# A change to a kernel

A Trainium2 kernel in Tile. Each change is traced through the code before it is run; then its result is given, and at the end why.

## The reference

~~~python
import numpy as np
def setup_inputs():
    batch, c, h, w = (16, 64, 64, 64)
    window_size = 8
    stride = 4
    return {'x': np.random.randn(batch, c, h, w).astype(np.float32), 'window_size': window_size, 'stride': stride}
def reference(x: np.ndarray, window_size: int, stride: int) -> np.ndarray:
    batch, c, h, w = x.shape
    n_h = (h - window_size) // stride + 1
    n_w = (w - window_size) // stride + 1
    result = np.zeros((batch, n_h, n_w, c, window_size, window_size), dtype=np.float32)
    for i in range(n_h):
        for j in range(n_w):
            h_start = i * stride
            w_start = j * stride
            result[:, i, j] = x[:, :, h_start:h_start + window_size, w_start:w_start + window_size].copy()
    return result
import numpy as _np_drawn
_drawn = setup_inputs
def setup_inputs():
    _np_drawn.random.seed(192896458)
    return _drawn()
~~~

## The kernel

This version passes the check below.

~~~python
from contextlib import ExitStack
import concourse.bass as bass
import concourse.tile as tile
from concourse import bass_utils, mybir
from concourse._compat import with_exitstack
@with_exitstack
def kernel_body(
    ctx: ExitStack,
    tc: tile.TileContext,
    x: bass.AP,
    window_size: int,
    stride: int,
    out: bass.AP,
):
    nc = tc.nc
    P = nc.NUM_PARTITIONS
    B, C, H, W = x.shape
    Bo, NH, NW, Co, WSo, WSo2 = out.shape
    WS = int(window_size)
    ST = int(stride)
    assert Bo == B and Co == C and WSo == WS and WSo2 == WS
    f32 = mybir.dt.float32
    i32 = mybir.dt.int32
    ALU = mybir.AluOpType
    CH = 2
    HQ = P // (B * CH)
    CL = C // CH
    RB = H // HQ
    NSLOT = RB // ST
    NWIN = NH * NW
    CFREE = C * WS * WS
    HP = P // CH
    YB = 8
    NY = B // YB
    QP = YB * HQ
    assert HQ == 4 and WS == 2 * ST and QP == 32 and NSLOT == 4
    lpool = ctx.enter_context(tc.tile_pool(name="lpool", bufs=1))
    ipool = ctx.enter_context(tc.tile_pool(name="ipool", bufs=1))
    gpool = ctx.enter_context(tc.tile_pool(name="gpool", bufs=1))
    PAD = W // 2
    Lt = lpool.tile([P, CL, RB * W + PAD], f32)
    L = Lt[:, :, 0 : RB * W].rearrange("p c (r w) -> p c r w", r=RB)
    x_v = x.rearrange("(y b) (ch cl) (hq r) w -> ch y hq b cl (r w)", y=NY, ch=CH, hq=HQ)
    SMALL, SPLIT = 2, 6
    def load(eng, ch, y, q, c0, c1):
        p0 = ch * HP + y * QP + q
        eng.dma_start(out=L[p0 : p0 + QP - HQ + 1 : HQ, c0:c1, :, :], in_=x_v[ch, y, q, :, c0:c1, :])
    def itile(name):
        return ipool.tile([P, 1], i32, name=name)
    pi, tb, tq, tc_, te, tu, idx, idx_y, idx_lo, idx_hi = (
        itile(n) for n in ("pi", "tb", "tq", "tc", "te", "tu", "idx", "idx_y", "idx_lo", "idx_hi")
    )
    LF = 3 * CFREE // 2
    NR = NW * CFREE // LF
    assert NR * LF == NW * CFREE
    FAR = float(2 * B * NWIN)
    nc.gpsimd.iota(pi[:, :], pattern=[[0, 1]], base=0, channel_multiplier=1)
    def bits(d, shift, mask):
        nc.vector.tensor_scalar(out=d[:, :], in0=pi[:, :], scalar1=shift, scalar2=mask, op0=ALU.logical_shift_right, op1=ALU.bitwise_and)
    def mul(d, a, m):
        nc.vector.tensor_scalar(out=d[:, :], in0=a[:, :], scalar1=float(m), scalar2=None, op0=ALU.mult)
    def tt(d, a, b, op):
        nc.vector.tensor_tensor(out=d[:, :], in0=a[:, :], in1=b[:, :], op=op)
    def line_of(d, a, mult, add):
        nc.vector.tensor_scalar(out=d[:, :], in0=a[:, :], scalar1=float(mult), scalar2=float(add), op0=ALU.mult, op1=ALU.add)
    def far(d, a, value):
        nc.vector.tensor_scalar(out=d[:, :], in0=a[:, :], scalar1=float(value), scalar2=FAR, op0=ALU.is_equal, op1=ALU.mult)
    bits(tb, 2, B - 1)
    nc.vector.tensor_scalar(out=tq[:, :], in0=pi[:, :], scalar1=2, scalar2=NSLOT * (HQ - 1), op0=ALU.logical_shift_left, op1=ALU.bitwise_and)
    bits(tc_, 6, 1)
    bits(te, 0, HP + HQ - 1)
    mul(tb, tb, NH)
    tt(tb, tb, tq, ALU.add)
    tt(tu, tb, tc_, ALU.add)
    mul(idx, tu, NR)
    bits(tq, 5, 1)
    mul(tq, tq, 1 - YB * NWIN)
    mul(tu, tu, NW)
    tt(idx_y, tu, tq, ALU.add)
    far(tb, te, HP + HQ - 1)
    tt(idx_hi, idx, tb, ALU.add)
    far(te, te, HQ - 1)
    line_of(tc_, tc_, -2 * NR, NR)
    tt(te, te, tc_, ALU.add)
    tt(idx_lo, idx, te, ALU.add)
    NG = 3
    TC = CFREE // (RB * W)
    FC = (8, 7)
    CP = RB * W + PAD
    GG = gpool.tile([P, NG * LF], f32)
    assert sum(FC) * CP <= NG * LF
    S = [GG[:, ch * FC[0] * CP : (ch * FC[0] + FC[ch]) * CP].rearrange("p (c f) -> p c f", c=FC[ch])[:, :, 0 : RB * W].rearrange("p c (r w) -> p c r w", r=RB) for ch in range(CH)]
    x_b = x.rearrange("b (ch cl) (hq r) w -> ch hq b cl (r w)", ch=CH, hq=HQ)
    for q in range(HQ):
        for ch in range(CH):
            s = S[ch][QP + q : QP + q + (B - 1) * HQ + 1 : HQ]
            (nc.scalar, nc.sync)[ch].dma_start(out=s, in_=x_b[ch, q, :, 0 : FC[ch], :])
    for y in range(NY):
        for q in range(HQ):
            mid = (FC[0] + CL) // 2
            for c0, c1 in [(FC[0] + SMALL, mid), (mid, CL)] if y * HQ + q < SPLIT else [(FC[0] + SMALL, CL)]:
                load(nc.sync, 0, y, q, c0, c1)
            load(nc.gpsimd, 0, y, q, FC[0], FC[0] + SMALL)
            load(nc.gpsimd, 1, y, q, FC[1], CL)
    PC = TC // 2
    moves = [(y, ch, c) for y in range(NY) for ch in range(CH) for c in range(0, FC[ch], PC)]
    for n, (y, ch, c) in enumerate(moves):
        e = min(c + PC, FC[ch])
        f = slice(QP + y * QP, QP + (y + 1) * QP)
        d = slice(ch * HP + y * QP, ch * HP + (y + 1) * QP)
        copy = nc.vector.tensor_copy if n % 3 else nc.scalar.copy
        tc.keep_in_program_order(copy(out=L[d, c:e, :, :], in_=S[ch][f, c:e]))
    o_v = out.rearrange("b i j c r w -> (b i j) (c r w)")
    o_l = out.rearrange("b i j c r w -> (b i j c r w)").rearrange("(n f) -> n f", f=LF)
    nxt = [min(p + 1, 31) for p in range(32)]
    same = list(range(32))
    act, dve = nc.scalar.copy, nc.vector.tensor_copy
    def shf(out, in_, mask=same):
        nc.vector.stream_shuffle(out=out, in_=in_, mask=mask)
    def free(st):
        tc.declare_no_dep(st.ins, group="stores", reason="each store writes rows of its own")
        tc.add_to_no_dep_group("stores", st.ins)
    def scatter(g, ix, rows, first):
        f = rows.shape[1]
        st = nc.gpsimd.indirect_dma_start(
            out=rows,
            out_offset=bass.IndirectOffsetOnAxis(ap=ix[:, 0:1], axis=0),
            in_=g,
            in_offset=None,
            element_offset=first * f,
            bounds_check=rows.shape[0] - 1,
            oob_is_err=False,
        )
        free(st)
    EARLY = 3
    at = 0
    def tile_():
        nonlocal at
        at += 1
        if at <= EARLY:
            return GG[:, (at - 1) * CFREE : at * CFREE]
        n = (at - EARLY - 2) % NG
        return GG[:, n * LF : (n + 1) * LF]
    def halves(g, n):
        return g[:, 0 : n * CFREE // 2].rearrange("p (n c r w) -> p n c r w", n=n, c=CL, r=WS)
    def part(y, j):
        t = tile_()[:, 0:CFREE]
        g = halves(t, CH)
        order = [(d, ch) for ch in range(CH) for d in range(P // QP)]
        for n, (d, ch) in enumerate(order):
            s, dj = d // NY, d % NY
            cols = slice((j + dj) * ST, (j + dj) * ST + WS)
            f = (ch * NY + y) * QP
            tc.keep_in_program_order(
                (act if n % 3 == 0 else dve)(
                    out=g[d * QP : (d + 1) * QP, ch],
                    in_=L[f : f + QP, :, s * ST : s * ST + WS, cols],
                )
            )
        scatter(t, idx_y, o_v, j + y * YB * NWIN)
    def line(k):
        j, ch = 3 * k // CH, 3 * k % CH
        return (j, ch, slice(0, 3, 2), 2), (j + ch, 1 - ch, slice(1, 2), 1)
    def windows(f, c, r, j, m):
        v = L[f, c, r, j * ST : j * ST + WS]
        return bass.AP(tensor=v.tensor, offset=v.offset, ap=[v.ap[0], [ST, m], *v.ap[1:]])
    every = slice(0, CL)
    crossed = 0
    def plain(k):
        t = tile_()
        g = halves(t, 3)
        for half in range(CH):
            for j, ch, n, m in line(k):
                f = slice(ch * HP, (ch + 1) * HP)
                d = slice(half * HP, (half + 1) * HP)
                copy = (shf if m == 1 else act) if half == 0 else (dve if m == 2 else act)
                copy(out=g[d, n], in_=windows(f, every, slice(half * ST, half * ST + WS), j, m))
        scatter(t, idx, o_l, k)
    def cross(k):
        nonlocal crossed
        t = tile_()
        g = halves(t, 3)
        turn = 1 - crossed % 2
        crossed += 1
        lo, hi = slice(turn * HP, (turn + 1) * HP), slice((1 - turn) * HP, (2 - turn) * HP)
        s = NSLOT - 2
        for j, ch, n, m in line(k):
            f = slice(ch * HP, (ch + 1) * HP)
            act(out=g[lo, n], in_=windows(f, every, slice(s * ST, s * ST + WS), j, m))
            shf(out=g[hi, n, :, ST:WS], in_=windows(f, every, slice(0, ST), j, m), mask=nxt)
        for j, ch, n, m in line(k):
            f = slice(ch * HP, (ch + 1) * HP)
            dve(out=g[hi, n, :, 0:ST], in_=windows(f, every, slice((s + 1) * ST, RB), j, m))
        scatter(t, (idx_hi, idx_lo)[turn], o_l, s * NR + k)
    for n in range(EARLY):
        part(0, 2 * n)
    ready = 2 * EARLY * CFREE // LF
    for n in range(EARLY):
        plain(ready + n)
        part(1, 2 * n)
    rest = list(range(ready + EARLY, NR - 1))
    per = NR // len(rest)
    for n, k in enumerate(rest):
        plain(k)
        for m in range(n * per, (n + 1) * per):
            cross(m)
    ACT_C = 12
    o_e = out.rearrange("b i j c r w -> b i (j c r w)")
    for s in range(2):
        t = tile_()
        g = halves(t, 3)
        for j, ch, n, m in line(NR - 1):
            for y in range(NY):
                d = slice(QP + y * QP, QP + (y + 1) * QP)
                f = slice(ch * HP + y * QP, ch * HP + (y + 1) * QP)
                for c0, c1, copy in ((0, ACT_C, act), (ACT_C, CL, dve)):
                    copy(out=g[d, n, c0:c1], in_=windows(f, slice(c0, c1), slice(s * ST, s * ST + WS), j, m))
        free(nc.sync.dma_start(out=o_e[:, s : s + (HQ - 1) * NSLOT + 1 : NSLOT, (NR - 1) * LF : NR * LF], in_=t[QP : QP + HP]))
_INS = ['x', 'window_size', 'stride']
_OUTS = [((16, 15, 15, 64, 8, 8), 'float32')]
_NUMBERS = {'window_size': 8, 'stride': 4}
def kernel(**inputs):
    import numpy as _np
    import concourse.bacc as _bacc
    import concourse.tile as _tile
    from concourse import mybir as _mybir
    from concourse.bass_utils import run_bass_kernel_spmd as _run
    nc = _bacc.Bacc("TRN2", target_bir_lowering=False, num_devices=1)
    arrays, args = {}, []
    for name in _INS:
        if name in _NUMBERS:
            args.append(_NUMBERS[name])
            continue
        a = _np.ascontiguousarray(inputs[name])
        if a.dtype.kind in "iu":
            a = a.astype(_np.int64)
        arrays[f"in_{name}_dram"] = a
        args.append(nc.dram_tensor(f"in_{name}_dram", a.shape, _mybir.dt.from_np(a.dtype), kind="ExternalInput").ap())
    for i, (shape, dtype) in enumerate(_OUTS):
        dt = _mybir.dt.from_np(_np.dtype(dtype))
        args.append(nc.dram_tensor(f"out_{i}_dram", shape, dt, kind="ExternalOutput").ap())
    with _tile.TileContext(nc) as tc:
        kernel_body(tc, *args)
    r = _run(nc, [arrays], core_ids=[0])
    got = tuple(r.results[0][f"out_{i}_dram"] for i in range(len(_OUTS)))
    return got[0]
~~~

## The check

Each version is built for the chip and then run in the instruction-level simulator with its race detector on. The run must end, and the outputs must be finite and agree with the reference within bounds. A version can fail by a data race, a semaphore race, a deadlock, NaN or inf, wrong values, a read of memory that it has not written, or a refusal by the build. The simulator fills memory that was never written with NaN and refuses most reads of bytes that still belong to an earlier tile. Tile gives a tile its slot at its first write; tiles of one tag take their slots in the order in which the code first writes them, while other ready work may be reordered; a deadlock over slots is found when the kernel is built.

## Change 1, to the kernel above

~~~diff
--- before.py
+++ after.py
@@ -47,13 +47,17 @@
         eng.dma_start(out=L[p0 : p0 + QP - HQ + 1 : HQ, c0:c1, :, :], in_=x_v[ch, y, q, :, c0:c1, :])
     def itile(name):
         return ipool.tile([P, 1], i32, name=name)
-    pi, tb, tq, tc_, te, tu, idx, idx_y, idx_lo, idx_hi = (
-        itile(n) for n in ("pi", "tb", "tq", "tc", "te", "tu", "idx", "idx_y", "idx_lo", "idx_hi")
+    pi, tb, tq, tc_, te, tu, tz, idx, idx_y, idx_lo, idx_hi, idx_z = (
+        itile(n) for n in ("pi", "tb", "tq", "tc", "te", "tu", "tz", "idx", "idx_y", "idx_lo", "idx_hi", "idx_z")
     )
     LF = 3 * CFREE // 2
     NR = NW * CFREE // LF
     assert NR * LF == NW * CFREE
     FAR = float(2 * B * NWIN)
+    ZC = 12
+    ZF = ZC * WS * WS
+    NZ = NW * CFREE // ZF
+    assert NZ * ZF == NW * CFREE
     nc.gpsimd.iota(pi[:, :], pattern=[[0, 1]], base=0, channel_multiplier=1)
     def bits(d, shift, mask):
         nc.vector.tensor_scalar(out=d[:, :], in0=pi[:, :], scalar1=shift, scalar2=mask, op0=ALU.logical_shift_right, op1=ALU.bitwise_and)
@@ -73,6 +77,9 @@
     tt(tb, tb, tq, ALU.add)
     tt(tu, tb, tc_, ALU.add)
     mul(idx, tu, NR)
+    mul(idx_z, tu, NZ)
+    line_of(tz, tc_, -2 * B * NH * NZ, 2 * B * NH * NZ)
+    tt(idx_z, idx_z, tz, ALU.add)
     bits(tq, 5, 1)
     mul(tq, tq, 1 - YB * NWIN)
     mul(tu, tu, NW)
@@ -88,6 +95,7 @@
     FC = (8, 7)
     CP = RB * W + PAD
     GG = gpool.tile([P, NG * LF], f32)
+    Z = gpool.tile([P, ZF], f32)
     assert sum(FC) * CP <= NG * LF
     S = [GG[:, ch * FC[0] * CP : (ch * FC[0] + FC[ch]) * CP].rearrange("p (c f) -> p c f", c=FC[ch])[:, :, 0 : RB * W].rearrange("p c (r w) -> p c r w", r=RB) for ch in range(CH)]
     x_b = x.rearrange("b (ch cl) (hq r) w -> ch hq b cl (r w)", ch=CH, hq=HQ)
@@ -112,6 +120,7 @@
         tc.keep_in_program_order(copy(out=L[d, c:e, :, :], in_=S[ch][f, c:e]))
     o_v = out.rearrange("b i j c r w -> (b i j) (c r w)")
     o_l = out.rearrange("b i j c r w -> (b i j c r w)").rearrange("(n f) -> n f", f=LF)
+    o_z = out.rearrange("b i j c r w -> (b i j c r w)").rearrange("(n f) -> n f", f=ZF)
     nxt = [min(p + 1, 31) for p in range(32)]
     same = list(range(32))
     act, dve = nc.scalar.copy, nc.vector.tensor_copy
@@ -176,6 +185,9 @@
                 copy = (shf if m == 1 else act) if half == 0 else (dve if m == 2 else act)
                 copy(out=g[d, n], in_=windows(f, every, slice(half * ST, half * ST + WS), j, m))
         scatter(t, idx, o_l, k)
+    def ends():
+        act(out=Z[HP:P, :].rearrange("p (c r w) -> p c r w", c=ZC, r=WS), in_=L[HP:P, CL - ZC : CL, ST : ST + WS, (NW - 1) * ST : (NW - 1) * ST + WS])
+        scatter(Z, idx_z, o_z, NZ - 1)
     def cross(k):
         nonlocal crossed
         t = tile_()
@@ -204,18 +216,21 @@
         plain(k)
         for m in range(n * per, (n + 1) * per):
             cross(m)
+        if n == 0:
+            ends()
     ACT_C = 12
     o_e = out.rearrange("b i j c r w -> b i (j c r w)")
     for s in range(2):
         t = tile_()
         g = halves(t, 3)
+        e = LF - ZF if s == 1 else LF
         for j, ch, n, m in line(NR - 1):
             for y in range(NY):
                 d = slice(QP + y * QP, QP + (y + 1) * QP)
                 f = slice(ch * HP + y * QP, ch * HP + (y + 1) * QP)
                 for c0, c1, copy in ((0, ACT_C, act), (ACT_C, CL, dve)):
                     copy(out=g[d, n, c0:c1], in_=windows(f, slice(c0, c1), slice(s * ST, s * ST + WS), j, m))
-        free(nc.sync.dma_start(out=o_e[:, s : s + (HQ - 1) * NSLOT + 1 : NSLOT, (NR - 1) * LF : NR * LF], in_=t[QP : QP + HP]))
+        free(nc.sync.dma_start(out=o_e[:, s : s + (HQ - 1) * NSLOT + 1 : NSLOT, (NR - 1) * LF : (NR - 1) * LF + e], in_=t[QP : QP + HP, 0:e]))
 _INS = ['x', 'window_size', 'stride']
 _OUTS = [((16, 15, 15, 64, 8, 8), 'float32')]
 _NUMBERS = {'window_size': 8, 'stride': 4}
~~~

### Trace

1. The hunks, in order.
- Two new int32 `[P, 1]` tiles, `tz` and `idx_z`, in `ipool`.
- Constants: `ZC = 12`, `ZF = 768`, `NZ = 15*4096/768 = 80`; the assert holds, 80*768 = 61440.
- Three VectorE instructions build `idx_z` from `tu` and `tc_`.
- A new tile `Z = gpool.tile([P, ZF], f32)`, 3072 bytes per partition, with its own tag.
- A new view `o_z` of `out`, rows of 768 elements, 240*80 = 19200 rows.
- `ends()`: one ScalarE copy into `Z[HP:P]`, one scatter of `Z`.
- `ends()` is called once, at `n == 0` of the `rest` loop.
- The last store for `s == 1` is cut to `e = 6144 - 768 = 5376` elements.

2. Space. `Lt`: 32*(1024+32)*4 = 135168 bytes. `GG`: 3*6144*4 = 73728. `Z`: 3072. These sum to 211968. The index tiles hold 4 bytes per partition each; at a padding of 32 bytes per partition, twelve take 384, for 212352 in all. The Trainium skill, page "SBUF — State Buffer", gives about 208 KiB usable after the descriptor scratch, which is about 212,800 bytes. The margin is about 500 bytes. Were each index tile padded to 128 bytes per partition, the total would be 213504, over by about 700. The passing code cannot settle this: it totals 208896 + 1280 = 210176 at the larger padding and fits either way. A padding of 32×128 B is 4096 bytes, 32 on each of 128 partitions, which gives the smaller sum. On that reading the build fits, narrowly.

3. The index. Partition p has bits ch(6), y(5), b low(4..2), q(1..0). `bits(tb, 2, B - 1)` gives b in 0..15, `tq = (p << 2) & 12 = 4q`, and `tc_` is bit 6. So `tu = 15b + 4q + tc_`. Is `tu` still unscaled when `mul(idx_z, tu, NZ)` reads it? `mul(tu, tu, NW)` comes after the new lines, and Tile orders that write after the read. Is `tc_` still 0 or 1? `line_of(tc_, tc_, -2 * NR, NR)` is later too. Then `tz = 38400 - 38400*tc_`, since 2*16*15*80 = 38400.
- p = 0: `idx_z = 0 + 38400`, above `bounds_check` = 19199, so skipped.
- p = 63: b = 15, q = 3, `tu` = 237, index 18960 + 38400 = 57360, skipped.
- p = 64: `tu` = 1, index 80.
- p = 127: `tu` = 238, index 19040; with `first = 79` the row is 19119, inside 19200.
All values are below 2^24, so fp32 arithmetic is exact. The 64 live indices are distinct.

4. The destination. Row `tu*80 + 79` is the last 768 elements of output row (b, i = 4q+1). Those are window j = 14, channels 52..63. The final loop with `s == 1` writes `o_e[:, 1:14:4]`, that is i = 1, 5, 9, 13, from column 9*6144 = 55296 for 5376 elements, up to 60672. The scatter covers 60672..61440. The two meet exactly, with no gap and no overlap. For `s == 0`, `e = LF` and the store is as before. The source `t[QP : QP + HP, 0:e]` has 64 partitions, matching 16*4 rows.

5. The values copied. `L[HP:P, CL - ZC : CL, ST : ST + WS, 56:64]` takes ch = 1, local channels 20..31, which are global channels 52..63. Rows 4..11 of block q are image rows 16q+4 to 16q+11, the window of i = 4q+1, whose start is 4i = 16q+4. Columns 56..63 are window j = 14. The shape [64, 12, 8, 8] equals the output view. Both operands are SBUF fp32 from partition 64, legal for ScalarE. These bytes are written by `load(nc.gpsimd, 1, y, q, FC[1], CL)`, channels 7..31, for every y and q, and Tile orders the read after them. The live half holds the right data.

6. Does any other store hit the same rows unordered? `free(st)` puts the scatter into the no-dependency group. In the `rest` loop `ready = 6*4096//6144 = 4`, `rest = [7, 8]`, `per = 5`. `plain` writes lines 4..8 only of rows with slots 0 and 1. `cross` writes all ten lines of slots 2 and 3. `part` writes windows 0..5. Line 9 of slot 1 belongs to the final store and to `ends()` alone, split as in step 4. No DRAM overlap arises.

7. Neighbours. On ScalarE the new copy stands between the `act` of `cross(4)` and those of `plain(8)`; it touches no `GG` bytes. `ends()` does not call `tile_()`, so `at` and the rotation over `NG = 3` are unchanged, and so is `crossed`. `Z` has one slot, one writer and one reader, so no slot wait can form a cycle. No block is removed. The shorter last store leaves 768 written elements of `t` unread, which harms nothing.

8. Who writes the bytes that the scatter reads? The call is `scatter(Z, idx_z, o_z, NZ - 1)`, and inside it `in_=g` is all of `Z`, partitions 0..127, paired with `ix[:, 0:1]` over 128 partitions. The only write to `Z` is `act(out=Z[HP:P, :]...)`, partitions 64..127. No memset or other line writes `Z[0:64]`. The older scatters differ: `plain` fills both halves through `for half in range(CH)`, `cross` fills `lo` and `hi`, and `part` fills all four `d` blocks, so even their skipped rows come from written bytes. Here the source pattern names 64 partitions × 3072 bytes that nothing ever wrote.

9. Does the skip save the read? Step 3 shows that exactly partitions 0..63 carry indices out of bounds, and `oob_is_err=False` drops their writes, so no NaN reaches `out`. Whether a skipped row also skips its source read, the Trainium skill does not say. The printed operand is the whole tile, and no line narrows it to `Z[HP:P]`. By the lines alone the instruction declares a read of unwritten SBUF, and it does so on every schedule.

10. Weighing. The indices, the destination, the data and the ordering all close. Two risks stay. The space sum of step 2 would stop the build first, but on the better reading it fits by about 500 bytes, so it is only possible. The read in step 8 is certain as an operand: `in_=g` spans `Z[0:64]`, never written. If the check tests the source row by row after the skip, the version passes with right values. The more likely outcome is that the scatter in `ends()` is refused for reading unwritten memory.

Verdict before the run: it reads memory that it has not written, or goes out of bounds (chance of passing: 38 in 100).

### Result

The version read memory that it had not written, or went out of bounds.

~~~text
RuntimeError: Attempt to read data for sbuf tensor Z_100 (id: 20) accessed memory that's partially uninitialized
~~~

## Why change 1 failed

Another version passed the same check. Against the failing version:

~~~diff
--- before.py
+++ after.py
@@ -186,7 +186,7 @@
                 copy(out=g[d, n], in_=windows(f, every, slice(half * ST, half * ST + WS), j, m))
         scatter(t, idx, o_l, k)
     def ends():
-        act(out=Z[HP:P, :].rearrange("p (c r w) -> p c r w", c=ZC, r=WS), in_=L[HP:P, CL - ZC : CL, ST : ST + WS, (NW - 1) * ST : (NW - 1) * ST + WS])
+        act(out=Z[:, :].rearrange("p (c r w) -> p c r w", c=ZC, r=WS), in_=L[:, CL - ZC : CL, ST : ST + WS, (NW - 1) * ST : (NW - 1) * ST + WS])
         scatter(Z, idx_z, o_z, NZ - 1)
     def cross(k):
         nonlocal crossed
~~~

In `ends()` the only write to `Z` is `act(out=Z[HP:P, :]...)`, partitions 64..127. `scatter(Z, idx_z, o_z, NZ - 1)` then passes all of `Z` as `in_=g`, 128 partitions × 3072 bytes, so partitions 0..63 are read unwritten. The message names the tensor, `Z_100`, as "partially uninitialized"; it names no instruction, but this scatter is the only reader of `Z` in the code.

The rule comes from the message: an unwritten part of the source is refused even though `idx_z` for partitions 0..63 is at least 38400, above `bounds_check` = 19199, and `oob_is_err=False` is meant to drop those rows. Of the older scatters only those of `cross` skip rows, through the `FAR` terms in `idx_hi` and `idx_lo`; `cross`, like `plain` and `part`, fills all 128 partitions first.

The passing version copies `L[:, CL - ZC : CL, ...]` into `Z[:, :]`. Partitions 0..63 of `L` are written there by `load(nc.sync, 0, y, q, c0, c1)`, local channels 10..31. Every byte of `Z` is then written, which removes the unwritten read; the added half is filler that the index still discards, so the output is meant to be the same.

Likely only the checker objects, since the code sends those rows out of bounds (not run).

The trace in hindsight. The forecast was right. Step 8 decided it: `in_=g` spans all of `Z`, and only `Z[HP:P]` is written. One wording in step 8 is too wide: "their skipped rows" holds only for `cross`, since `idx` and `idx_y` stay in bounds for `plain` and `part`; the conclusion does not depend on it. The result settles the doubt of steps 9 and 10: dropping rows 0..63 by index does not save the read in the simulator. It also settles step 2, which rested on a reading of the padding: the build fitted, and the passing version allocates the same tiles. The recount gives 135168 + 73728 + 3072 + 384 = 212352 against about 212,800. Steps 3 to 6 agree with the pass of the near version, whose index and last store are unchanged.

To carry over. When a new tile feeds an indirect scatter that drops some partitions by an out-of-bounds index, compare the partitions named by `in_` with the partitions written: the simulator refuses unwritten source bytes even in the dropped rows.
